# A change to a kernel

A Trainium2 kernel in Tile for eight cores. Each change is traced through the code before it is run; then its result is given, and at the end why.

## The inputs

From the reference program:

~~~python
D_MODEL = 2048
BATCH = 1
SEQ = 256
DEPTH = 2
HEAD_DIM = 64
SGU_WIDTH = D_MODEL // 2
N_SGU_HEADS = SGU_WIDTH // HEAD_DIM
SGU_HEAD_DIM = SGU_WIDTH // N_SGU_HEADS
CHUNK = 128
ATTN_WIDTH = D_MODEL - SGU_WIDTH
N_Q_HEADS = ATTN_WIDTH // HEAD_DIM
N_KV_HEADS = 4
GROUP = N_Q_HEADS // N_KV_HEADS
WINDOW = 128
BLOCK = 128
NUM_BUCKETS = 32
MAX_DISTANCE = 128
IN_WIDTH = 2 * SGU_WIDTH + N_Q_HEADS * HEAD_DIM + 2 * N_KV_HEADS * HEAD_DIM
D_FF = -(-8 * D_MODEL // (3 * 256)) * 256
EPS = 1e-6
NEG_INF = -1e30
kernel_name = "hybrid_sgu_swa_sink_trunk"
_drawn_inputs = setup_float32
def setup_float32(seed: int = 0) -> dict:
    key = jax.random.key(0)
    ks = jax.random.split(key, 20)
    f32 = jnp.float32
    nrm = lambda k, shape, sc: jax.random.normal(k, shape, f32) * sc
    gain = lambda k, shape: 1.0 + 0.02 * jax.random.normal(k, shape, f32)
    return {
        "x": jax.random.normal(ks[0], (BATCH, SEQ, D_MODEL), f32),
        "rel_bias": nrm(ks[1], (NUM_BUCKETS, N_Q_HEADS), 0.1),
        "norm1_g": gain(ks[2], (DEPTH, D_MODEL)),
        "w_in": nrm(ks[3], (DEPTH, D_MODEL, IN_WIDTH), D_MODEL ** -0.5),
        "sgu_norm_g": gain(ks[4], (DEPTH, N_SGU_HEADS, SGU_HEAD_DIM)),
        "sgu_w": nrm(ks[5], (DEPTH, N_SGU_HEADS, CHUNK, CHUNK), CHUNK ** -0.5),
        "sgu_b": gain(ks[6], (DEPTH, N_SGU_HEADS, CHUNK)),
        "q_norm_g": gain(ks[7], (DEPTH, HEAD_DIM)),
        "k_norm_g": gain(ks[8], (DEPTH, HEAD_DIM)),
        "sinks": nrm(ks[9], (DEPTH, N_Q_HEADS), 0.5),
        "out_norm_a": gain(ks[10], (DEPTH, SGU_WIDTH)),
        "out_norm_b": gain(ks[11], (DEPTH, ATTN_WIDTH)),
        "w_out": nrm(ks[12], (DEPTH, D_MODEL, D_MODEL), D_MODEL ** -0.5),
        "norm2_g": gain(ks[13], (DEPTH, D_MODEL)),
        "w_gate": nrm(ks[14], (DEPTH, D_MODEL, D_FF), D_MODEL ** -0.5),
        "w_up": nrm(ks[15], (DEPTH, D_MODEL, D_FF), D_MODEL ** -0.5),
        "w_down": nrm(ks[16], (DEPTH, D_FF, D_MODEL), D_FF ** -0.5),
    }
def setup_float32(seed=0):
    import zlib
    import numpy as np
    out = dict(_drawn_inputs(seed))
    spreads = {}
    factors = {'sgu_norm_g': 7.437,
     'sgu_b': 4.959,
     'q_norm_g': 4.72,
     'k_norm_g': 4.646,
     'out_norm_a': 3.962,
     'out_norm_b': 3.755,
     'norm2_g': 3.852,
     'sinks': 5.55}
    for name, (base, spread) in spreads.items():
        noise = np.random.default_rng([zlib.crc32(name.encode()), seed]).standard_normal(out[name].shape)
        drawn = base * np.exp(spread * noise) if base else spread * noise
        out[name] = __import__('jax').numpy.asarray(drawn.astype(out[name].dtype))
    for name, factor in factors.items():
        out[name] = (out[name] * factor).astype(out[name].dtype)
    return out
def setup_inputs():
    return {k: jnp.asarray(v).astype(jnp.bfloat16) for k, v in setup_float32(0).items()}
~~~

## The kernel

This version passes the check below. Parts that the changes do not touch are left out, as marked.

~~~python
import math
import ml_dtypes
import numpy as np
import concourse.bass as bass
from concourse import mybir
BF = mybir.dt.bfloat16
F32 = mybir.dt.float32
F16 = mybir.dt.float16
I32 = mybir.dt.int32
ACT = mybir.ActivationFunctionType
ALU = mybir.AluOpType
AX = mybir.AxisListType
NCORE = 8
D = 2048
KC = 16
DEPTH = 2
FF = 704
FG = ((0, 384), (384, 320))
EPS = 1e-6
NEG = -1e30
GRP = [list(range(8))]
RS_K, RS_M, RS_A, RS_B = 0.5904024839401245, 1594403072.0, -2.0283148808302176, 1.8489747711995892
# ... lines 23 to 38 left out
def _bucket(n):
    n = np.maximum(n, 0)
    nf = np.maximum(n, 1).astype(np.float32)
    large = 16 + (np.log(nf / np.float32(16)) / np.float32(math.log(8.0)) * np.float32(16)).astype(np.int32)
    return np.where(n < 16, n, np.minimum(large, 31))
def _onehot():
    oh = np.zeros((33, 384), np.float32)
    oh[32, :] = NEG
    for i in range(128, 256):
        oh[32, i] = 0.0
        oh[int(_bucket(np.array([255 - i]))[0]), i] = 1.0
    return oh.astype(ml_dtypes.bfloat16)
def kernel(tc, ins, outs):
# ... lines 52 to 58 left out
    scr = nc.dram_tensor("rb_scr", [2, 384], BF)
    pid = nc.sync.partition_id()
    gpid = nc.gpsimd.partition_id()
    import contextlib
    with contextlib.ExitStack() as st:
        const = st.enter_context(tc.sbuf_pool(name="const", bufs=1))
        wp = st.enter_context(tc.sbuf_pool(name="wp", bufs=1))
        sb = st.enter_context(tc.sbuf_pool(name="sb", bufs=1))
        pz = st.enter_context(tc.psum_pool(name="pz", bufs=1))
        ptp = st.enter_context(tc.psum_pool(name="ptp", bufs=2))
        pde = st.enter_context(tc.psum_pool(name="pde", bufs=4))
        xin = []
        for b in range(2):
            xt = const.tile([128, D], BF, name=f"xin{b}")
            xin.append(xt)
        xres = [const.tile([128, 256], F32, name=f"xres{b}") for b in range(2)]
        xown = [const.tile([128, 256], BF, name=f"xown{b}") for b in range(2)]
        win = [wp.tile([128, KC, 512], BF, name=f"win{l}") for l in range(1)] * 2
        wo = [wp.tile([128, KC, 256], BF, name=f"wo{l}") for l in range(1)] * 2
        wg1 = wp.tile([128, KC, 320], BF, name="wg_1")
        wu1 = wp.tile([128, KC, 320], BF, name="wu_1")
        wg = [[wp.tile([128, KC, 384], BF, name=f"wg{l}_0"), wg1] for l in range(2)]
        wu = [[wp.tile([128, KC, 384], BF, name=f"wu{l}_0"), wu1] for l in range(2)]
        wd = [wp.tile([128, 6, D], BF, name="wd")] * 2
        kvo = (pid // 2) * 64
        loads = []
        def wdma(out, in_, depth=5):
            d = nc.sync.dma_start(out=out, in_=in_)
            if depth and len(loads) >= depth:
                tc.add_manual_dep(
                    d.ins, loads[-depth].ins.name,
                    mybir.DependencyInfo(mybir.DependencyClass.Sync, mybir.DependencyReason.DATA),
                    reason="bounded prefetch",
                )
            loads.append(d)
        def load_win(l, part, depth=5):
            w = ins["w_in"][l]
            for q in range(4):
                cs = slice(4 * q, 4 * q + 4)
                rows_ = w[512 * q : 512 * q + 512, :]
                rows_ = rows_.rearrange("(c p) n -> p c n", p=128)
                pieces = (
                    ((0, pid * 128 + 2048, 128), (128, kvo + 3072, 64), (192, kvo + 3328, 64)),
                    ((256, pid * 128, 128), (384, pid * 128 + 1024, 128)),
                )[part]
                for dst, off, n in pieces:
                    wdma(win[l][:, cs, dst : dst + n], rows_[:, :, bass.ds(off, n)], depth)
        def load_wo(l, depth=5):
            w = ins["w_out"][l].rearrange("(c p) n -> p c n", p=128)
            for q in range(4):
                cs = slice(4 * q, 4 * q + 4)
                wdma(wo[l][:, cs, :], w[:, cs, :], depth)
        def load_gu(l, groups=(0, 1)):
            for g in groups:
                o, n = FG[g]
                for w, t in (("w_gate", wg), ("w_up", wu)):
                    src = ins[w][l].rearrange("(c p) n -> p c n", p=128)
                    for q in range(8):
                        cs = slice(2 * q, 2 * q + 2)
                        wdma(t[l][g][:, cs, :], src[:, cs, o : o + n])
        def load_wd(l):
            if l == 0:
                nc.gpsimd.memset(wd[l][64:128, 5, :], 0.0)
            for k in range(6):
                n = 128 if k < 5 else 64
                for hf in range(2):
                    wdma(
                        wd[l][0:n, k, 1024 * hf : 1024 * hf + 1024],
                        ins["w_down"][l][128 * k : 128 * k + n, 1024 * hf : 1024 * hf + 1024],
                    )
        nc.scalar.preload_act_table(ACT.Gelu)
        def load_x(b):
            for hf in range(2):
                nc.sync.dma_start(
                    out=xin[b][:, 1024 * hf : 1024 * hf + 1024],
                    in_=x_in[0, 128 * b : 128 * b + 128, 1024 * hf : 1024 * hf + 1024],
                )
        load_x(0)
        load_win(0, 0, 0)
        load_win(0, 1, 0)
        sw = const.tile([128, 4, 128], BF, name="sw")
        mask = const.tile([128, 128], BF, name="mask")
        gs = const.tile([128, 4, 64], BF, name="gs")
        nc.sync.dma_start(out=sw[:], in_=ins["sgu_w"][:, :, :, :].rearrange("l h t s -> t (l h) s"))
        nc.sync.dma_start(out=mask[:], in_=c_mask[:, :])
        nc.sync.dma_start(
            out=gs[:].rearrange("p a d -> p (a d)"),
            in_=ins["sgu_norm_g"][:, :, :].rearrange("l h d -> (l h d)").unsqueeze(0).to_broadcast([128, 256]),
        )
        load_x(1)
        for b in range(2):
            nc.sync.dma_start(out=xown[b][:], in_=x_in[0, 128 * b : 128 * b + 128, bass.ds(pid * 256, 256)])
        load_wo(0, 0)
        load_gu(0)
        ident = const.tile([128, 128], BF, name="ident")
        nc.scalar.dma_start(out=ident[:], in_=c_ident[:, :])
        identh = const.tile([128, 128], F16, name="identh")
        nc.vector.tensor_copy(identh[:], ident[:])
        rows0 = const.tile([16, 128], BF, name="rows0")
        nc.scalar.dma_start(out=rows0[:], in_=ins["norm1_g"][0].rearrange("(c p) -> c p", p=128))
        oh = const.tile([33, 384], BF, name="oh")
        nc.gpsimd.dma_start(out=oh[:], in_=c_oh[:, :])
        relb = const.tile([33, 2], BF, name="relb")
        nc.vector.memset(relb[:], 1.0)
        nc.gpsimd.dma_start(out=relb[0:32, :], in_=ins["rel_bias"][:, :])
        rows = const.tile([18, 128], BF, name="rows")
        for h in range(2):
            nc.gpsimd.dma_start(out=rows[10:12, 64 * h : 64 * h + 64], in_=ins["q_norm_g"][:, :])
            nc.gpsimd.dma_start(out=rows[12:14, 64 * h : 64 * h + 64], in_=ins["k_norm_g"][:, :])
        nc.gpsimd.dma_start(
            out=rows[0:2, :], in_=ins["norm1_g"][1, bass.ds(gpid * 256, 256)].rearrange("(c p) -> c p", p=128)
        )
        nc.gpsimd.dma_start(out=rows[2:6, :], in_=ins["norm2_g"][:, :].rearrange("l (c p) -> (l c) p", p=128))
        nc.gpsimd.dma_start(out=rows[6:8, :], in_=ins["out_norm_a"][:, :])
        nc.gpsimd.dma_start(out=rows[8:10, :], in_=ins["out_norm_b"][:, :])
        nc.gpsimd.dma_start(out=rows[14:18, :], in_=ins["sgu_b"][:, :, :].rearrange("l h t -> (l h) t"))
        anti = const.tile([128, 128], BF, name="anti")
        nc.gpsimd.dma_start(out=anti[:], in_=c_anti[:, :])
        snk = const.tile([128, 4], BF, name="snk")
        nc.gpsimd.dma_start(
            out=snk[:], in_=ins["sinks"][:, :].rearrange("l h -> (l h)").unsqueeze(0).to_broadcast([128, 4])
        )
        G = const.tile([128, 34], F32, name="G")
        gs8 = const.tile([128, 4, 64], F32, name="gs8")
        nsnk = const.tile([128, 4], F32, name="nsnk")
        rbs = const.tile([2, 384], BF, name="rbs")
        T = const.tile([128, 2, 256], BF, name="T")
        wT = const.tile([128, 4, 128], BF, name="wT")
        SQD = math.sqrt(float(D))
        def constants():
            yield "at", 3500
            yield "pe", 16
            pg0 = ptp.tile([128, 16], BF, name="pg0", tag="tp")
            nc.tensor.transpose(pg0[:], rows0[:], ident[0:16, 0:16])
            yield "dve", 90
            nc.vector.tensor_scalar(out=G[:, 0:16], in0=pg0[:], scalar1=SQD, scalar2=None, op0=ALU.mult)
            yield "at", 5600
            yield "pe", 384
            prb = ptp.tile([2, 384], F32, name="prb", tag="tp")
            nc.tensor.matmul(prb[:], lhsT=relb[:], rhs=oh[:], start=True, stop=True)
            yield "act", 1000
            nc.scalar.copy(rbs[:], prb[:])
            nc.scalar.dma_start(out=scr[:, :], in_=rbs[:])
            yield "at", 9300
            yield "act", 400
            nc.scalar.dma_start(out=T[:], in_=bass.AP(scr, 0, [[1, 128], [384, 2], [1, 256]]))
            yield "at", 11000
            yield "pe", 18
            pg = ptp.tile([128, 18], BF, name="pg", tag="tp")
            nc.tensor.transpose(pg[:], rows[:], ident[0:18, 0:18])
            yield "dve", 450
            nc.vector.tensor_copy(G[:, 16:34], pg[:])
            nc.vector.tensor_scalar(out=G[:, 16:22], in0=G[:, 16:22], scalar1=SQD, scalar2=None, op0=ALU.mult)
            nc.vector.tensor_scalar(out=G[:, 22:26], in0=G[:, 22:26], scalar1=32.0, scalar2=None, op0=ALU.mult)
            nc.vector.tensor_scalar(out=G[:, 28:30], in0=G[:, 28:30], scalar1=8.0, scalar2=None, op0=ALU.mult)
            yield "set", "G"
            yield "at", 17700
            yield "pe", 512
            pw = ptp.tile([128, 4, 128], BF, name="pw", tag="tp")
            for i in range(4):
                nc.tensor.transpose(pw[:, i, :], sw[:, i, :], ident[:])
            yield "dve", 620
            nc.vector.tensor_tensor(out=wT[:], in0=pw[:], in1=mask[:].unsqueeze(1).to_broadcast([128, 4, 128]), op=ALU.mult)
            yield "dve", 70
            nc.vector.tensor_scalar(out=nsnk[:], in0=snk[:], scalar1=-1.0, scalar2=None, op0=ALU.mult)
            nc.gpsimd.tensor_scalar(out=gs8[:], in0=gs[:], scalar1=8.0, scalar2=None, op0=ALU.mult)
            yield "set", "W"
            yield "at", 21500
            for b in range(2):
                nc.gpsimd.tensor_copy(xres[b][:], xown[b][:])
            yield "set", "xres"
        qTz = [const.tile([128, 2, 128], F16, name=f"qTz{b}") for b in range(2)]
        hbuf = [const.tile([128, 768], BF, name=f"h{b}") for b in range(2)]
        for b in range(2):
            nc.gpsimd.memset(qTz[b][:], 0.0)
            nc.gpsimd.memset(hbuf[b][:, 704:768], 0.0)
        mixs = [const.tile([128, 260], BF, name=f"mixs{b}") for b in range(2)]
        xs = [const.tile([128, 258], F16, name=f"xs{b}") for b in range(2)]
        part = xin
        rA = [const.tile([128, NCORE, 260], BF, name=f"rA{b}") for b in range(2)]
        rD = [const.tile([128, NCORE, 256], BF, name=f"rD{b}") for b in range(2)]
        rX = [const.tile([128, NCORE, 258], F16, name=f"rX{b}") for b in range(2)]
        fin = [const.tile([128, 256], BF, name=f"fin{b}") for b in range(2)]
        xT0 = [const.tile([128, KC, 128], F16, name=f"xT0_{b}") for b in range(2)]
        rF = [t[:].bitcast(BF).rearrange("p c t -> p (c t)").rearrange("p (r f) -> p r f", r=NCORE) for t in xT0]
        kT = [const.tile([128, 256], F16, name=f"kT{l}") for l in range(2)]
        vb = [[const.tile([128, 64], BF, name=f"vb{l}{b}") for b in range(2)] for l in range(2)]
        def rstd(dst, src, n, eps=None):
            w = src.shape[1]
            xh = sb.tile([128, w], F32, name="nxh", bufs=6)
            y = sb.tile([128, w], F32, name="ny", bufs=4)
            t = sb.tile([128, w], F32, name="nt", bufs=4)
            yield "dve", 80
            nc.vector.tensor_scalar(
                out=xh[:], in0=src, scalar1=float(n * EPS) if eps is None else eps, scalar2=RS_K, op0=ALU.add, op1=ALU.mult
            )
            yield "dve", 70
            nc.vector.tensor_scalar(
                out=y[:].bitcast(I32), in0=xh[:].bitcast(I32), scalar1=-0.5, scalar2=RS_M, op0=ALU.mult, op1=ALU.add
            )
            if w == 1:
                yield "dve", 130
                nc.vector.scalar_tensor_tensor(out=t[:], in0=y[:], scalar=y[:], in1=xh[:], op0=ALU.mult, op1=ALU.mult)
            else:
                yield "dve", 70
                nc.vector.tensor_tensor(out=t[:], in0=y[:], in1=y[:], op=ALU.mult)
                yield "dve", 70
                nc.vector.tensor_tensor(out=t[:], in0=t[:], in1=xh[:], op=ALU.mult)
            yield "dve", 70
            nc.vector.scalar_tensor_tensor(out=xh[:], in0=t[:], scalar=RS_A, in1=t[:], op0=ALU.add, op1=ALU.mult)
            yield "dve", 70
            nc.vector.scalar_tensor_tensor(out=dst, in0=xh[:], scalar=RS_B, in1=y[:], op0=ALU.add, op1=ALU.mult)
        scl = [const.tile([128, 1], F32, name=f"scl{b}") for b in range(2)]
        eps = [const.tile([128, 1], F32, name=f"eps{b}") for b in range(2)]
        def set_eps(b):
            nc.vector.tensor_scalar(
                out=eps[b][:], in0=scl[b][:], scalar1=scl[b][:], scalar2=float(D * EPS), op0=ALU.mult, op1=ALU.mult
            )
        def xstat(b):
            ss = sb.tile([128, 1], F32, name=f"ss{b}", bufs=2)
# ... lines 279 to 281 left out
            r = sb.tile([128, 1], F32, name=f"r{b}", bufs=2)
            yield from rstd(r[:], ss[:], D, eps=eps[b][:])
            e64 = sb.tile([128, 1], F32, name=f"e64{b}", bufs=2)
# ... lines 285 to 289 left out
            nc.vector.tensor_tensor(out=scl[b][:], in0=scl[b][:], in1=r[:], op=ALU.mult)
            yield "dve", 130
            set_eps(b)
            return r, e64
        st0 = [const.tile([128, 1], F32, name=f"st0_{b}") for b in range(2)]
        hT = [const.tile([128, 6, 128], BF, name=f"hT{b}") for b in range(2)]
        XT_AT = (2800, 18500)
        QKV_AT = [5700, 7400, 8900, 10100]
        UV_AT = [12000, 13800, 15300, 16700]
        EXCH = 2600
        def start(b):
            yield "at", XT_AT[b]
            sh = sb.tile([128, 4], F32, name="sh", bufs=2)
            jk = rD[b][:].rearrange("p r f -> p (r f)")
            def sq_act(i):
                cs = slice(512 * i, 512 * i + 512)
                yield "act", 520
                nc.scalar.activation(jk[:, cs], xin[b][:, cs], ACT.Square, accum_out=sh[:, i : i + 1])
            def sq_dve(i):
                cs = slice(512 * i, 512 * i + 512)
                yield "dve", 600
                nc.vector.scalar_tensor_tensor(
                    out=jk[:, cs], in0=xin[b][:, cs], scalar=1.0, in1=xin[b][:, cs],
                    op0=ALU.mult, op1=ALU.mult, accum_out=sh[:, i : i + 1],
                )
            def second():
                yield "at", XT_AT[b] + 950
                yield from sq_dve(3)
                yield "set", ("sq", b)
            yield "spawn", second()
            yield from sq_act(0)
            yield from sq_act(1)
            yield "at", XT_AT[b] + 950
            yield from sq_act(2)
            yield "wait", ("sq", b)
            yield "dve", 70
            nc.vector.tensor_reduce(out=st0[b][:], in_=sh[:], axis=AX.X, op=ALU.add)
            yield from rstd(scl[b][:], st0[b][:], D)
            dg = [sb.tile([128, 128], BF, name=f"dg{i}", bufs=2) for i in range(2)]
            yield "dve", 100
            nc.vector.tensor_scalar(out=dg[0][:], in0=ident[:], scalar1=scl[b][:], scalar2=None, op0=ALU.mult)
            yield "dve", 130
            nc.vector.scalar_tensor_tensor(
                out=dg[1][:], in0=ident[:], scalar=scl[b][:], in1=dg[0][:], op0=ALU.mult, op1=ALU.subtract
            )
            for q in range(4):
                yield "pe", 1024
                if b == 0 and q == 2:
                    px = pz.tile([128, 4, 128], F32, name="px", tag="z1")
                elif b == 0 and q == 3:
                    px = pde.tile([128, 4, 128], F32, name="px", tag="de")
                else:
                    px = ptp.tile([128, 4, 128], F32, name="px", tag="tp")
                for i in range(4):
                    c = 4 * q + i
                    for h in range(2):
                        nc.tensor.matmul(
                            px[:, i, :], lhsT=xin[b][:, 128 * c : 128 * c + 128], rhs=dg[h][:], start=(h == 0), stop=(h == 1)
                        )
                yield "spawn", xt_part(b, q, px)
        def xt_part(b, q, px):
            def on_act(i0):
                yield "act", 251 * (4 - i0)
                for i in range(i0, 4):
                    c = 4 * q + i
                    nc.scalar.activation(xT0[b][:, c, :], px[:, i, :], ACT.Copy, scale=G[:, c : c + 1])
            def on_dve(n):
                yield "dve", 150 * n
                nc.vector.tensor_tensor(
                    out=xT0[b][:, 4 * q : 4 * q + n, :],
                    in0=px[:, 0:n, :],
                    in1=G[:, 4 * q : 4 * q + n].unsqueeze(2).to_broadcast([128, n, 128]),
                    op=ALU.mult,
                )
# ... lines 364 to 371 left out
        def lhs_x(b, l, c):
            if l == 0:
                return xT0[b][:, c, :]
            return rX[b][:, c // 2, (c % 2) * 128 : (c % 2) * 128 + 128]
        def stage_ab(cc, sem, l, b):
            r, e64 = 1.0, None
            rr = {}
            if l:
                def stats():
                    rr["r"], rr["e"] = yield from xstat(b)
                    yield "set", ("r", l, b)
                yield "spawn", stats()
            early = l == 0 and b == 1
            if not early:
                yield "acq", "z"
            zs = [None, None]
            def mm(i, q):
                if zs[i] is None:
                    pool, tag = (pde, "de") if early else (pz, f"z{i}")
                    zs[i] = pool.tile([128, 512], F32, name=f"z{i}", tag=tag)
                for c in range(4 * q, 4 * q + 4):
                    nc.tensor.matmul(
                        zs[i][:, 0:256], lhsT=lhs_x(b, l, c), rhs=win[l][:, c, 256 * i : 256 * i + 256],
                        start=(c == 0), stop=(c == KC - 1),
                    )
            for q in range(4):
                if l == 0:
                    yield "wait", ("xt", b, q)
                    yield "at", QKV_AT[q]
                yield "pe", 4 * 256
                mm(0, q)
            if l:
                yield "wait", ("r", l, b)
                r, e64 = rr["r"][:], rr["e"][:]
            if not early:
                yield "spawn", attention(l, b, zs[0], r, e64)
            for q in range(4):
                if l == 0:
                    yield "at", UV_AT[q]
                yield "pe", 4 * 256
                mm(1, q)
            if b == 1 and l + 1 < DEPTH:
                load_win(l + 1, 0)
                load_win(l + 1, 1)
            if not early:
                yield "rel", "z"
            else:
                yield "wait", ("mix", 0, 0)
                yield "spawn", attention(l, b, zs[0], r, e64)
            yield from sgu(l, b, zs[1], r)
            yield "wait", ("attn", l, b)
            mx = mixs[b]
            cc.remote_dma_broadcast_einops(
                rA[b][:].bitcast(F32), mx[:].bitcast(F32), remote_sem=sem, repeat="R p f -> S p R f"
            )
            cc.wait_inc(sem, 16, acquire=[rA[b][:]])
            yield "set", ("mix", l, b)
            yield "d", EXCH
        def attention(l, b, z, r, e64):
            mx = mixs[b]
            stats = mx[:, 256:260].bitcast(F32)
            s3 = sb.tile([128, 3], F32, name="s3", bufs=2)
            j3 = sb.tile([128, 192], BF, name="j3q", bufs=2)
            yield "act", 700
            for h in (2, 0, 1):
                nc.scalar.activation(
                    j3[:, 64 * h : 64 * h + 64], z[:, 64 * h : 64 * h + 64], ACT.Square, accum_out=s3[:, h : h + 1]
                )
            nc.scalar.activation(vb[l][b][:], z[:, 192:256], ACT.Copy, scale=r)
            r3 = sb.tile([128, 3], F32, name="r3", bufs=2)
            yield from rstd(r3[:], s3[:], 64, eps=e64)
            qn = sb.tile([128, 4, 64], F16, name="qn", bufs=2)
            yield "dve", 460
            nc.vector.tensor_scalar(
                out=qn[:, 2:4, :],
                in0=z[:, 128:192].unsqueeze(1).to_broadcast([128, 2, 64]),
                scalar1=r3[:, 2:3],
                scalar2=None,
                op0=ALU.mult,
            )
            nc.vector.tensor_tensor(
                out=qn[:, 0:2, :],
                in0=z[:, 0:128].rearrange("p (h d) -> p h d", d=64),
                in1=r3[:, 0:2].unsqueeze(2).to_broadcast([128, 2, 64]),
                op=ALU.mult,
            )
            if l == 0:
                yield "wait", "G"
            yield "pe", 256
            tq = ptp.tile([128, 256], F16, name="tq", tag="tp")
            nc.tensor.transpose(tq[:, 128:256], qn[:, 2:4, :].rearrange("p h d -> p (h d)"), identh[:])
            nc.tensor.transpose(tq[:, 0:128], qn[:, 0:2, :].rearrange("p h d -> p (h d)"), identh[:])
            def k_part():
                yield "dve", 192
                nc.vector.tensor_scalar(
                    out=kT[l][:, 128 * b : 128 * b + 128], in0=tq[:, 128:256], scalar1=G[:, 28 + l : 29 + l], scalar2=None, op0=ALU.mult
                )
                yield "set", ("kv", l, b)
            yield "spawn", k_part()
            yield "act", 500
            for h in range(2):
                ps = slice(64 * h, 64 * h + 64)
                nc.scalar.activation(qTz[b][ps, h, :], tq[ps, 0:128], ACT.Copy, scale=G[ps, 26 + l : 27 + l])
            for j in range(b + 1):
                yield "wait", ("kv", l, j)
            if l == 0:
                yield "wait", "W"
            nk = 128 * (b + 1)
            yield "pe", 4 * nk
            sc = ptp.tile([128, 2, 256], F32, name="sc", tag="tp")
            scv = sc[:, :, 0:nk]
            nc.tensor.matmul(scv, lhsT=anti[:], rhs=T[:, :, 256 - nk : 256], start=True, stop=False, skip_group_check=True)
            for h in range(2):
                nc.tensor.matmul(
                    sc[:, h, 0:nk], lhsT=qTz[b][:, h, :], rhs=kT[l][:, 0:nk], start=False, stop=(h == 1), skip_group_check=True
                )
            nm = sb.tile([128, 2], F32, name="nm", bufs=2)
            yield "dve", 331 + 267 * b
            nc.vector.tensor_reduce(out=nm[:], in_=scv, axis=AX.X, op=ALU.max, negate=True)
            nm2 = sb.tile([128, 2], F32, name="nm2", bufs=2)
            yield "dve", 71
            nc.vector.tensor_tensor(out=nm2[:], in0=nm[:], in1=nsnk[:, 2 * l : 2 * l + 2], op=ALU.min)
            es = sb.tile([128, 2], F32, name="es", bufs=2)
            den = sb.tile([128, 2], F32, name="den", bufs=2)
            P = sb.tile([128, 2, 256], BF, name="P", bufs=2)
            def sink_part():
                yield "dve", 71
                nc.vector.tensor_tensor(out=es[:], in0=nm2[:], in1=nsnk[:, 2 * l : 2 * l + 2], op=ALU.subtract)
                yield "act", 95, "exp"
                nc.scalar.activation(es[:], es[:], ACT.Exp)
                yield "set", ("exp", l, b)
                yield "wait", ("P", l, b)
                yield "dve", 71
                nc.vector.tensor_tensor(out=rd[:], in0=den[:], in1=es[:], op=ALU.add)
                yield "dve", 81
                nc.vector.reciprocal(rd[:], rd[:])
                yield "set", ("rd", l, b)
            rd = sb.tile([128, 2], F32, name="rd", bufs=2)
            if l == 0 and b == 0:
                yield "wait", "gelu00"
            yield "act", 690 + 210 * b, "exp"
            for h in range(2):
                nc.scalar.activation(
                    P[:, h, 0:nk], sc[:, h, 0:nk], ACT.Exp, bias=nm2[:, h : h + 1], accum_out=den[:, h : h + 1]
                )
            yield "set", ("P", l, b)
            yield "spawn", sink_part()
            yield "pe", 256 * (b + 1)
            tp = ptp.tile([128, 2, 2, 128], BF, name="tpP", tag="tp")
            PT = sb.tile([128, 2, 2, 128], BF, name="PT", bufs=2)
            for h in range(2):
                for j in range(b + 1):
                    nc.tensor.transpose(tp[:, h, j, :], P[:, h, 128 * j : 128 * j + 128], ident[:])
            yield "dve", 198 + 133 * b
            nc.vector.tensor_copy(PT[:, :, 0 : b + 1, :], tp[:, :, 0 : b + 1, :])
            yield "pe", 128 * (b + 1)
            pv = ptp.tile([128, 2, 64], F32, name="pv", tag="tp")
            for h in range(2):
                for j in range(b + 1):
                    nc.tensor.matmul(
                        pv[:, h, :], lhsT=PT[:, h, j, :], rhs=vb[l][j][:], start=(j == 0), stop=(j == b)
                    )
            yield "wait", ("rd", l, b)
            ob = sb.tile([128, 2, 64], BF, name="ob", bufs=2)
            yield "dve", 202
            nc.vector.tensor_tensor(out=ob[:], in0=pv[:], in1=rd[:].unsqueeze(2).to_broadcast([128, 2, 64]), op=ALU.mult)
            yield "spawn", norm_part(("sb", l, b), ob, stats[:, 1:2])
            yield "pe", 128
            tb = ptp.tile([128, 128], BF, name="tb", tag="tp")
            nc.tensor.transpose(tb[:], ob[:].rearrange("p h d -> p (h d)"), ident[:])
            yield "dve", 192
            nc.vector.tensor_scalar(
                out=mx[:, 128:256], in0=tb[:], scalar1=G[:, 24 + l : 25 + l], scalar2=None, op0=ALU.mult
            )
            yield "wait", ("sb", l, b)
            yield "set", ("attn", l, b)
        def norm_part(tok, o, dst):
            j1 = sb.tile([128, 128], BF, name="j1", bufs=2)
            yield "act", 300
            nc.scalar.activation(j1[:], o[:].rearrange("p h d -> p (h d)"), ACT.Square, accum_out=dst)
            yield "set", tok
        def sgu(l, b, z, r):
            mx = mixs[b]
            stats = mx[:, 256:260].bitcast(F32)
            uv = sb.tile([128, 256], BF, name=f"uv{b}")
            s2 = sb.tile([128, 2], F32, name="s2", bufs=2)
            j0 = sb.tile([128, 128], BF, name="j0", bufs=2)
            yield "act", 700, "gelu"
            nc.scalar.activation(uv[:, 128:256], z[:, 128:256], ACT.Gelu, scale=r)
            for h in range(2):
                nc.scalar.activation(
                    j0[:, 64 * h : 64 * h + 64], uv[:, 128 + 64 * h : 192 + 64 * h], ACT.Square, accum_out=s2[:, h : h + 1]
                )
            def u_part():
                yield "act", 158, "gelu"
                nc.scalar.activation(uv[:, 0:128], z[:, 0:128], ACT.Gelu, scale=r)
            yield "spawn", u_part()
            if l == 0 and b == 0:
                yield "set", "gelu00"
            rv = sb.tile([128, 2], F32, name="rv", bufs=2)
            yield from rstd(rv[:], s2[:], 64)
            if l == 0:
                yield "wait", "W"
            vn = sb.tile([128, 2, 64], BF, name="vn", bufs=2)
            yield "dve", 390
            for h in range(2):
                nc.vector.scalar_tensor_tensor(
                    out=vn[:, h, :], in0=uv[:, 128 + 64 * h : 192 + 64 * h], scalar=rv[:, h : h + 1],
                    in1=gs8[:, 2 * l + h, :], op0=ALU.mult, op1=ALU.mult,
                )
            yield "pe", 128
            pg2 = ptp.tile([128, 128], F32, name="pgate", tag="tp")
            for h in range(2):
                nc.tensor.matmul(pg2[:, 64 * h : 64 * h + 64], lhsT=wT[:, 2 * l + h, :], rhs=vn[:, h, :], start=True, stop=True)
            oa = sb.tile([128, 2, 64], BF, name="oa", bufs=2)
            yield "dve", 390
            for h in range(2):
                nc.vector.scalar_tensor_tensor(
                    out=oa[:, h, :], in0=pg2[:, 64 * h : 64 * h + 64], scalar=G[:, 30 + 2 * l + h : 31 + 2 * l + h],
                    in1=uv[:, 64 * h : 64 * h + 64], op0=ALU.add, op1=ALU.mult,
                )
            yield "spawn", norm_part(("sa", l, b), oa, stats[:, 0:1])
            yield "pe", 128
            ta = ptp.tile([128, 128], BF, name="ta", tag="tp")
            nc.tensor.transpose(ta[:], oa[:].rearrange("p h d -> p (h d)"), ident[:])
            yield "dve", 192
            nc.vector.tensor_scalar(
                out=mx[:, 0:128], in0=ta[:], scalar1=G[:, 22 + l : 23 + l], scalar2=None, op0=ALU.mult
            )
            yield "wait", ("sa", l, b)
        def send_x(cc, sem, b, xb, gcol, then=None):
            def sq_part():
                j3 = sb.tile([128, 256], BF, name="j3", bufs=2)
                yield "act", 400
                nc.scalar.activation(j3[:], xb[:], ACT.Square, accum_out=xs[b][:, 256:258].bitcast(F32))
                yield "set", ("sx", b, gcol)
            yield "spawn", sq_part()
            yield "pe", 256
            tx = ptp.tile([128, 2, 128], F16, name="tx", tag="tp")
# ... lines 611 to 618 left out
            )
            yield "wait", ("sx", b, gcol)
            cc.remote_dma_broadcast_einops(
                rX[b][:].bitcast(F32), xs[b][:].bitcast(F32), remote_sem=sem, repeat="R p f -> S p R f"
# ... lines 623 to 630 left out
        def stage_c(cc, sem, l, b):
            ss = sb.tile([128, 2], F32, name="ssab", bufs=2)
            rab = sb.tile([128, 2], F32, name="rab", bufs=2)
            rs = sb.tile([128, 1], F32, name="rs", bufs=2)
            def stats():
                yield "dve", 85
                nc.vector.tensor_reduce(
                    out=ss[:], in_=rA[b][:, :, 256:260].bitcast(F32).rearrange("p r s -> p s r"), axis=AX.X, op=ALU.add
                )
                yield from rstd(rab[:], ss[:], 1024)
                yield "dve", 70
                nc.vector.tensor_tensor(out=rs[:], in0=rab[:, 1:2], in1=scl[b][:], op=ALU.mult)
                yield "set", ("rab", l, b)
            yield "spawn", stats()
            yield "acq", "z"
            ys = [pz.tile([128, 512], F32, name=f"y{i}", tag=f"z{i}") for i in range(2)]
            t1 = sb.tile([128, 256], F32, name="t1", bufs=2)
            t2 = sb.tile([128, 256], F32, name="t2", bufs=1)
            def half0():
                yield "wait", ("rab", l, b)
                if l == 0:
                    yield "wait", "xres"
                yield "dve", 396
                nc.vector.scalar_tensor_tensor(
                    out=t1[:], in0=ys[0][:, 0:256], scalar=rab[:, 0:1], in1=xres[b][:], op0=ALU.mult, op1=ALU.add
                )
                yield "dve", 263
                nc.vector.tensor_scalar(out=t2[:], in0=t1[:], scalar1=scl[b][:], scalar2=None, op0=ALU.mult)
                yield "set", ("t2", l, b)
# ... lines 660 to 675 left out
            yield "rel", "z"
            yield "wait", ("t2", l, b)
            xb = sb.tile([128, 256], F16, name="xb", bufs=2)
            yield "dve", 396
# ... lines 680 to 688 left out
        def stage_d(l, b):
            rr = {}
            def stats():
                r, _ = yield from xstat(b)
                rh = sb.tile([128, 1], F32, name="rh", bufs=4)
                yield "dve", 70
                nc.vector.tensor_scalar(out=rh[:], in0=r[:], scalar1=0.5, scalar2=None, op0=ALU.mult)
                rr["r"], rr["rh"] = r, rh
                yield "set", ("rd", l, b, "d")
            yield "spawn", stats()
            for g, (o, n) in enumerate(FG):
                pgt = pde.tile([128, 512], F32, name="pgt", tag="de")
                put = pde.tile([128, 512], F32, name="put", tag="de")
# ... lines 702 to 714 left out
        warmt = const.tile([128, 512], BF, name="warmt")
        nc.vector.memset(warmt[:], 0.0)
        def silu_part(l, b, g, pt, rr, n):
            yield "wait", ("rd", l, b, "d")
            r, rh = rr["r"], rr["rh"]
            sg = sb.tile([128, 384], F32, name="sg", bufs=2)
            gr = sb.tile([128, 384], F32, name="gr", bufs=1)
# ... lines 722 to 731 left out
        def h_part(l, b, g, put, o, n):
            yield "wait", ("sg", l, b, g)
            yield "dve", 469
            nc.vector.tensor_tensor(out=hbuf[b][:, o : o + n], in0=put[:, 0:n], in1=sgs[l, b, g][:, 0:n], op=ALU.mult)
            yield "set", ("h", l, b, g)
        def stage_e(cc, sem, l, b):
            pd = [None] * 4
            def mm(n, ks):
                if pd[n] is None:
                    pd[n] = pde.tile([128, 512], F32, name="pd", tag="de")
                for kk in ks:
                    nc.tensor.matmul(
                        pd[n][:], lhsT=hT[b][:, kk, :], rhs=wd[l][:, kk, 512 * n : 512 * n + 512],
                        start=(kk == 0), stop=(kk == 5),
                    )
            def th_group(g):
                yield "wait", ("h", l, b, g)
                yield "pe", 384
                th = ptp.tile([128, 3, 128], BF, name="th", tag="tp")
                for j in range(3):
                    nc.tensor.transpose(th[:, j, :], hbuf[b][:, 384 * g + 128 * j : 384 * g + 128 * j + 128], ident[:])
                yield "act", 480
                nc.scalar.copy(hT[b][:, 3 * g : 3 * g + 3, :], th[:])
                yield "set", ("hT", l, b, g)
            yield "spawn", th_group(0)
            yield "spawn", th_group(1)
            yield "wait", ("hT", l, b, 0)
            for n in range(4):
                yield "pe", 1536
                mm(n, (0, 1, 2))
            yield "wait", ("hT", l, b, 1)
            def evac(n):
                dst = part[b][:, 512 * n : 512 * n + 512]
                if n % 2 == 0:
                    yield "act", 620
                    nc.scalar.copy(dst, pd[n][:])
                else:
                    yield "dve", 598
                    nc.vector.tensor_copy(dst, pd[n][:])
                yield "set", ("part", l, b, n)
# ... lines 772 to 779 left out
            for n in range(4):
                yield "wait", ("part", l, b, n)
            cc.remote_dma_broadcast_einops(
                rD[b][:], part[b][:].rearrange("p (s f) -> p s f", s=8), remote_sem=sem, rearrange="R p S f -> S p R f"
# ... lines 784 to 786 left out
        def stage_f(cc, sem, l, b):
            last = l + 1 == DEPTH
            if not last:
                t3 = sb.tile([128, 256], F32, name="t3", bufs=2)
                nc.gpsimd.tensor_scalar(out=t3[:], in0=xres[b][:], scalar1=scl[b][:], scalar2=None, op0=ALU.mult)
            yield "pe", 2048
            pf = ptp.tile([128, 256], F32, name="pf", tag="tp")
            for q in range(NCORE):
                nc.tensor.matmul(pf[:], lhsT=ident[:], rhs=rD[b][:, q, :], start=(q == 0), stop=(q == NCORE - 1))
            if not last:
                xb = sb.tile([128, 256], F16, name="xb", bufs=2)
# ... lines 798 to 811 left out
        def chain(cc, sems, b):
            yield from start(b)
            if b == 0:
                yield "wait", ("xt", 0, 2)
            if b == 1:
                load_wd(0)
            for l in range(DEPTH):
                yield from stage_ab(cc, next(sems), l, b)
                yield from stage_c(cc, next(sems), l, b)
                yield "bulk", 1
                yield "acq", "de"
                yield from stage_d(l, b)
                yield from stage_e(cc, next(sems), l, b)
                yield from stage_f(cc, next(sems), l, b)
        def warm():
            scratch = pde.tile([128, 512], F32, name="scratch", tag="de")
            yield "at", 300
            while not done.get("x"):
                yield "pe", 512
                nc.tensor.matmul(scratch[:], lhsT=warmt[:, 0:128], rhs=warmt[:], start=True, stop=True)
        def drive(chains):
            th = [dict(g=c, c=(0, 1, -1, 2)[i], ready=0.0, bulk=2 * (i == 3), want=None, tok=None, step=None) for i, c in enumerate(chains)]
            free = {"pe": 0.0, "act": 0.0, "dve": 0.0}
            held, toks, table = {}, {}, "gelu"
            while th:
                best = None
                for n, x in enumerate(th):
                    if held.get(x["want"], x["c"]) != x["c"] or (x["tok"] is not None and x["tok"] not in toks):
                        continue
                    at = x["ready"] if x["tok"] is None else max(x["ready"], toks[x["tok"]])
                    if x["want"]:
                        at = max(at, toks.get(("free", x["want"]), 0.0))
                    if x["step"] is None:
                        key = (at, 0, 0, 0, n)
                    else:
                        key = (max(at, free[x["step"][0]]), 1, x["bulk"], x["c"], n)
                    if best is None or key < best[0]:
                        best = (key, x, at)
                assert best is not None, [(x["c"], x["want"], x["tok"]) for x in th]
                _, x, at = best
                x["ready"] = at
                x["tok"] = None
                if x["want"]:
                    held[x["want"]] = x["c"]
                    x["want"] = None
                if x["step"] is not None:
                    eng, cost, *tab = x["step"]
                    t0 = max(at, free[eng])
                    if eng == "pe":
                        free[eng] = t0 + cost / (1.2 if t0 < 8500 else 1.95)
                        x["ready"], x["lag"] = free[eng], 80
                    else:
                        if tab and tab[0] != table:
                            t0 = max(t0, free[eng] + 1283)
                            table = tab[0]
# ... lines 867 to 894 left out
                elif a == "set":
                    toks[d] = x["ready"]
                elif a == "wait":
                    x["tok"] = d
        shared = [t[:] for g in (rA, rD, rX, xT0) for t in g]
        with tc.collective(replica_groups=GRP, shared_outs=shared, sems=16) as cc:
            it = iter(cc.sems)
            sems = [[next(it) for _ in range(8)] for _ in range(2)]
            E = mybir.EngineType
# ... lines 904 to 908 left out
~~~

## The check

Each version is built for the chip and then run in the instruction-level simulator with its race detector on. The run must end, and the outputs must be finite and agree with the reference within bounds. A version can fail by a data race, a semaphore race, a deadlock, NaN or inf, wrong values, a read of memory that it has not written, or a refusal by the build. The simulator fills memory that was never written with NaN and refuses most reads of bytes that still belong to an earlier tile. Tile gives a tile its slot at its first write; tiles of one tag take their slots in the order in which the code first writes them, while other ready work may be reordered; a deadlock over slots is found when the kernel is built.

## Change 1, to the kernel above

~~~diff
--- before.py
+++ after.py
@@ -82,7 +82,7 @@
         wd = [wp.tile([128, 6, D], BF, name="wd")] * 2
         kvo = (pid // 2) * 64
         loads = []
-        def wdma(out, in_, depth=5):
+        def wdma(out, in_, depth=4):
             d = nc.sync.dma_start(out=out, in_=in_)
             if depth and len(loads) >= depth:
                 tc.add_manual_dep(
@@ -135,6 +135,7 @@
                 )
         load_x(0)
         load_win(0, 0, 0)
+        load_x(1)
         load_win(0, 1, 0)
         sw = const.tile([128, 4, 128], BF, name="sw")
         mask = const.tile([128, 128], BF, name="mask")
@@ -145,7 +146,6 @@
             out=gs[:].rearrange("p a d -> p (a d)"),
             in_=ins["sgu_norm_g"][:, :, :].rearrange("l h d -> (l h d)").unsqueeze(0).to_broadcast([128, 256]),
         )
-        load_x(1)
         for b in range(2):
             nc.sync.dma_start(out=xown[b][:], in_=x_in[0, 128 * b : 128 * b + 128, bass.ds(pid * 256, 256)])
         load_wo(0, 0)
@@ -212,7 +212,7 @@
             nc.vector.tensor_scalar(out=G[:, 22:26], in0=G[:, 22:26], scalar1=32.0, scalar2=None, op0=ALU.mult)
             nc.vector.tensor_scalar(out=G[:, 28:30], in0=G[:, 28:30], scalar1=8.0, scalar2=None, op0=ALU.mult)
             yield "set", "G"
-            yield "at", 17700
+            yield "at", 19200
             yield "pe", 512
             pw = ptp.tile([128, 4, 128], BF, name="pw", tag="tp")
             for i in range(4):
@@ -227,10 +227,8 @@
             for b in range(2):
                 nc.gpsimd.tensor_copy(xres[b][:], xown[b][:])
             yield "set", "xres"
-        qTz = [const.tile([128, 2, 128], F16, name=f"qTz{b}") for b in range(2)]
         hbuf = [const.tile([128, 768], BF, name=f"h{b}") for b in range(2)]
         for b in range(2):
-            nc.gpsimd.memset(qTz[b][:], 0.0)
             nc.gpsimd.memset(hbuf[b][:, 704:768], 0.0)
         mixs = [const.tile([128, 260], BF, name=f"mixs{b}") for b in range(2)]
         xs = [const.tile([128, 258], F16, name=f"xs{b}") for b in range(2)]
@@ -241,7 +239,7 @@
         fin = [const.tile([128, 256], BF, name=f"fin{b}") for b in range(2)]
         xT0 = [const.tile([128, KC, 128], F16, name=f"xT0_{b}") for b in range(2)]
         rF = [t[:].bitcast(BF).rearrange("p c t -> p (c t)").rearrange("p (r f) -> p r f", r=NCORE) for t in xT0]
-        kT = [const.tile([128, 256], F16, name=f"kT{l}") for l in range(2)]
+        qk = [[const.tile([128, 2, 128], F16, name=f"qk{l}{b}") for b in range(2)] for l in range(2)]
         vb = [[const.tile([128, 64], BF, name=f"vb{l}{b}") for b in range(2)] for l in range(2)]
         def rstd(dst, src, n, eps=None):
             w = src.shape[1]
@@ -293,10 +291,10 @@
             return r, e64
         st0 = [const.tile([128, 1], F32, name=f"st0_{b}") for b in range(2)]
         hT = [const.tile([128, 6, 128], BF, name=f"hT{b}") for b in range(2)]
-        XT_AT = (2800, 18500)
+        XT_AT = (2800, 11000)
         QKV_AT = [5700, 7400, 8900, 10100]
-        UV_AT = [12000, 13800, 15300, 16700]
-        EXCH = 2600
+        UV_AT = [13500, 15300, 16800, 18200]
+        EXCH = 3300
         def start(b):
             yield "at", XT_AT[b]
             sh = sb.tile([128, 4], F32, name="sh", bufs=2)
@@ -416,7 +414,6 @@
             if not early:
                 yield "rel", "z"
             else:
-                yield "wait", ("mix", 0, 0)
                 yield "spawn", attention(l, b, zs[0], r, e64)
             yield from sgu(l, b, zs[1], r)
             yield "wait", ("attn", l, b)
@@ -461,17 +458,12 @@
             tq = ptp.tile([128, 256], F16, name="tq", tag="tp")
             nc.tensor.transpose(tq[:, 128:256], qn[:, 2:4, :].rearrange("p h d -> p (h d)"), identh[:])
             nc.tensor.transpose(tq[:, 0:128], qn[:, 0:2, :].rearrange("p h d -> p (h d)"), identh[:])
-            def k_part():
-                yield "dve", 192
-                nc.vector.tensor_scalar(
-                    out=kT[l][:, 128 * b : 128 * b + 128], in0=tq[:, 128:256], scalar1=G[:, 28 + l : 29 + l], scalar2=None, op0=ALU.mult
-                )
-                yield "set", ("kv", l, b)
-            yield "spawn", k_part()
-            yield "act", 500
-            for h in range(2):
-                ps = slice(64 * h, 64 * h + 64)
-                nc.scalar.activation(qTz[b][ps, h, :], tq[ps, 0:128], ACT.Copy, scale=G[ps, 26 + l : 27 + l])
+            yield "dve", 335
+            nc.vector.tensor_tensor(
+                out=qk[l][b][:], in0=tq[:].rearrange("p (s t) -> p s t", s=2),
+                in1=G[:, 26 + l : 29 + l : 2].unsqueeze(2).to_broadcast([128, 2, 128]), op=ALU.mult,
+            )
+            yield "set", ("kv", l, b)
             for j in range(b + 1):
                 yield "wait", ("kv", l, j)
             if l == 0:
@@ -482,9 +474,12 @@
             scv = sc[:, :, 0:nk]
             nc.tensor.matmul(scv, lhsT=anti[:], rhs=T[:, :, 256 - nk : 256], start=True, stop=False, skip_group_check=True)
             for h in range(2):
-                nc.tensor.matmul(
-                    sc[:, h, 0:nk], lhsT=qTz[b][:, h, :], rhs=kT[l][:, 0:nk], start=False, stop=(h == 1), skip_group_check=True
-                )
+                hs = slice(64 * h, 64 * h + 64)
+                for j in range(b + 1):
+                    nc.tensor.matmul(
+                        sc[:, h, 128 * j : 128 * j + 128], lhsT=qk[l][b][hs, 0, :], rhs=qk[l][j][hs, 1, :],
+                        start=False, stop=(h == 1 and j == b), skip_group_check=True,
+                    )
             nm = sb.tile([128, 2], F32, name="nm", bufs=2)
             yield "dve", 331 + 267 * b
             nc.vector.tensor_reduce(out=nm[:], in_=scv, axis=AX.X, op=ALU.max, negate=True)
@@ -565,6 +560,9 @@
             def u_part():
                 yield "act", 158, "gelu"
                 nc.scalar.activation(uv[:, 0:128], z[:, 0:128], ACT.Gelu, scale=r)
+                if l == 0 and b == 0:
+                    yield "act", 0, "exp"
+                    nc.scalar.preload_act_table(ACT.Exp)
             yield "spawn", u_part()
             if l == 0 and b == 0:
                 yield "set", "gelu00"
@@ -827,8 +825,8 @@
             scratch = pde.tile([128, 512], F32, name="scratch", tag="de")
             yield "at", 300
             while not done.get("x"):
-                yield "pe", 512
-                nc.tensor.matmul(scratch[:], lhsT=warmt[:, 0:128], rhs=warmt[:], start=True, stop=True)
+                yield "pe", 256
+                nc.tensor.matmul(scratch[:, 0:256], lhsT=warmt[:, 0:128], rhs=warmt[:, 0:256], start=True, stop=True)
         def drive(chains):
             th = [dict(g=c, c=(0, 1, -1, 2)[i], ready=0.0, bulk=2 * (i == 3), want=None, tok=None, step=None) for i, c in enumerate(chains)]
             free = {"pe": 0.0, "act": 0.0, "dve": 0.0}
~~~

### Trace

1. The hunks in diff order.
 - `wdma` default depth goes 5 to 4 (DMA ordering only).
 - `load_x(1)` moves between the two `load_win(0, …)` parts (`xin[1]`).
 - The `constants` time for `pw` goes 17700 to 19200 (tag `tp`).
 - `qTz` and its memset are removed.
 - `kT` is replaced by `qk[l][b]`, [128, 2, 128] F16.
 - `XT_AT`, `UV_AT` and `EXCH` change (emission order).
 - The early chain loses `yield "wait", ("mix", 0, 0)`.
 - `k_part` and the two ACT copies become one DVE multiply from `tq` into `qk`.
 - The score matmuls become 64-row slices into `sc`.
 - An Exp table preload is added in `u_part`.
 - `warm` writes 256 columns of `scratch` instead of 512.

2. Prefetch depth. `load_win` and `load_wo` pass their own depth, so only `load_gu` and `load_wd` see 4. The edge then points at `loads[-4]`, an earlier DMA on the same issuing engine. Each edge goes backwards in issue order, so no cycle arises.

3. Moved `load_x(1)`. It writes `xin[1]`, first read by `sq_act(0)` of `start(1)`, now emitted from time 11000. Tile tracks that write and read on the tile itself, so the earlier emission time costs only waiting.

4. Space. Removed: `qTz`, 2 × 512 B, and `kT`, 2 × 512 B, giving 2048 B per partition. Added: `qk`, 4 × 512 B, giving 2048 B. The sum is unchanged.

5. The new scale. `G[:, 26 + l : 29 + l : 2]` gives columns 26 and 28 for l = 0, and 27 and 29 for l = 1. `G[:, 16:34]` holds `rows` 0 to 17, so 26 and 27 are the q gains (rows 10, 11) and 28 and 29 the k gains (rows 12, 13), already multiplied by 8. `tq[:, 0:128]` is q and `tq[:, 128:256]` is k, so s = 0 takes the q gain and s = 1 the k gain. The DVE operation has one PSUM input, `tq`, one SBUF input, and an SBUF output; that is legal.

6. Who writes `qk` before its read? For b = 1, j runs over 0 and 1. `qk[l][0]` and `qk[l][1]` are each written whole by their own chain, and `("kv", l, j)` is awaited for each j. Keeping four tiles means b = 1 never overwrites k of b = 0. No unwritten bytes are read.

7. Arithmetic of the new scores. In the old form `qTz` held head h on rows 64h to 64h+63 and zeros elsewhere, against all 128 rows of `kT`. Now `hs` is 0:64 or 64:128. `qn[:, 2:4, :]` holds k twice, so both halves of the transposed k carry the same head. The contraction over 64 rows gives the old sum without its zeros. For b = 1 the column blocks are 0:128 and 128:256 per head. The values are right if the writes land.

8. Accumulation bits. `sc` is [128, 2, 256] F32, 512 × 4 = 2048 B, one bank. The anti-diagonal matmul with start clears the bank's bits and sets those of `scv`. All later ones use `start=False` and add. For b = 0 there are two, for b = 1 four, with stop only at h = 1, j = b. The flags are in order.

9. Can the score matmuls overlap on the array? The order for b = 0 is:
 - anti, 128 rows, into `sc` columns 0:128 of both heads;
 - h = 0 with `qk[l][0][0:64, 0, :]`, rows 0–63;
 - h = 1 with `qk[l][0][64:128, 0, :]`, rows 64–127.
 
 The operands start at partitions 0 and 64, so the last two are different row tiles of the array. The Trainium skill's TensorE page says small-K matmuls in distinct row groups run concurrently, with starts a few ns apart. Both write M = 128 partitions, hence all four quadrants, of the single bank of `sc`; h = 0 goes to byte 0 and h = 1 to byte 1024. Disjoint columns do not help: the skill's PSUM page states that TensorE writes from different row tiles into one bank × quadrant at once raise a collision or give wrong sums, and that software must synchronise them.

10. Does any line order h = 0 before h = 1? Both are on the tensor engine, inside one `yield "pe", 4 * nk` step, with no DVE or ACT instruction between. Tile gives two TensorE instructions into one bank queue order only, which is not enough across row tiles. For b = 1 the adjacent pair is (h = 0, j = 1) and (h = 1, j = 0): rows 0–63 into columns 128:256 and rows 64–127 into columns 256:384, the same bank. The pattern recurs for l = 0, 1 and b = 0, 1. The removed `qTz` zeros made every score matmul 128 rows, hence one row tile; that protection is gone. This stands as an unordered bank conflict.

11. Removed `("mix", 0, 0)` wait. Attention of b = 1 still waits on `("kv", 0, 0)` and `"W"`. Its `z` tiles sit in `pde` (4 slots: `scratch`, `px`, `z0`, `z1`), and `px` frees when its copies end. Chain 1's attention and sgu need `ptp` only, and no longer need chain 0 to finish.

 Could both `ptp` slots hold `sc` tiles that wait for each other? `sc` of chain 0 is read by the max and by Exp, the latter emitted after `"gelu00"`, which comes from `z1` and asks for no `ptp` slot. `sc` of chain 1 needs only DVE and ACT. No cycle is visible; `xt_part` and the end of `drive` are partly left out.

12. Remaining items. The first version's `start(1)` scratch, `jk` in `rD[1]`, is still used before stage E fills it, and Tile sees the local accesses. The Exp preload is an ACT instruction between `u_part`'s Gelu and the Exp, with no memory operand; a later Gelu of chain 1 needs its own table, which the Trainium skill says is loaded before each activation that needs one. `warm` writes and reads only initialised `warmt`; `scratch` is never read.

13. Weighing. Only step 10 leaves a fault, and it sits on every attention block, first at l = 0. It concerns two PE writes from row tiles 0 and 64 into one PSUM bank with nothing between. The doubt is whether the simulator's detector models row-tile overlap. Forecast: the run is expected to be stopped on a PSUM bank conflict between the h = 0 and h = 1 score matmuls.

Verdict before the run: it fails with a data race (chance of passing: 27 in 100).

### Result

The version failed with a data race.

~~~text
concourse.bass_interp.WorkerRaceCondition: Worker process crashed during simulation: 1 (exit code 1), 2 (exit code 1), 3 (exit code 1), 4 (exit code 1), 5 (exit code 1), 6 (exit code 1), 7 (exit code 1), 8 (exit code 1)
Worker 1 raised bass_rust.PsumBankConflict: PSUM bank conflict (core 0): PE WRITE(sc_571) and the earlier PE WRITE(sc_571) both use PSUM bank 3, partitions 0-31, and nothing orders them: the earlier instruction is PE instruction #340 and engine PE is only synchronized with PE instructions through #294. PSUM collision: two Tensor Engine matmuls from different row tiles (stationary operands at SBUF partitions 0 and 64, tiling mode 64x128) write the same PSUM bank quadrant (partitions 0-127 and 0-127) without ordering. The PE array runs different row tiles of one tiling mode concurrently; on trn2 [cut]
Prior Instruction I-573 :  PE Matmult out=[dt.float32@sc_571_set:[[512, 128], [1, 128]]] in=[dt.float16@qk00_249_set+128:[[256, 64], [1, 128]], dt.float16@qk00_249_set:[[256, 64], [1, 128]]] start_tensor_calc=False stop_tensor_calc=False tile_size=(64, 128) tile_position=(0, 0) ldweights=False  layer=timed_kernel
Current Instruction I-574 :  PE Matmult out=[dt.float32@sc_571_set+256:[[512, 128], [1, 128]]] in=[dt.float16@qk00_249_set+16512:[[256, 64], [1, 128]], dt.float16@qk00_249_set+16384:[[256, 64], [1, 128]]] start_tensor_calc=False stop_tensor_calc=True tile_size=(64, 128) tile_position=(64, 0) ldweights=False  update:S[PE_88]+=3 layer=timed_kernel
Prior Instruction Traceback:
File "kernel.py", line 903, in kernel
drive([chain(cc, iter(sems[0]), 0), chain(cc, iter(sems[1]), 1), constants(), warm()])
File "kernel.py", line 869, in drive
a, *d = next(x["g"])
File "kernel.py", line 479, in attention
nc.tensor.matmul(
Current Instruc
~~~

## Trying a fix

Step 10 found this fault. The message's I-573 and I-574 are the h = 0 and h = 1 score matmuls of `qk00`, positions (0, 0) and (64, 0), both in bank 3 through `sc_571`. A repair must put both heads on one row tile. Transposing each head separately onto partitions 0 to 63 does so without zero padding or another bank.

~~~diff
--- before.py
+++ after.py
@@ -240,5 +240,6 @@
         xT0 = [const.tile([128, KC, 128], F16, name=f"xT0_{b}") for b in range(2)]
         rF = [t[:].bitcast(BF).rearrange("p c t -> p (c t)").rearrange("p (r f) -> p r f", r=NCORE) for t in xT0]
-        qk = [[const.tile([128, 2, 128], F16, name=f"qk{l}{b}") for b in range(2)] for l in range(2)]
+        qT = [const.tile([64, 2, 128], F16, name=f"qT{b}") for b in range(2)]
+        kT = [const.tile([64, 256], F16, name=f"kT{l}") for l in range(2)]
         vb = [[const.tile([128, 64], BF, name=f"vb{l}{b}") for b in range(2)] for l in range(2)]
         def rstd(dst, src, n, eps=None):
@@ -456,11 +457,13 @@
                 yield "wait", "G"
             yield "pe", 256
-            tq = ptp.tile([128, 256], F16, name="tq", tag="tp")
-            nc.tensor.transpose(tq[:, 128:256], qn[:, 2:4, :].rearrange("p h d -> p (h d)"), identh[:])
-            nc.tensor.transpose(tq[:, 0:128], qn[:, 0:2, :].rearrange("p h d -> p (h d)"), identh[:])
-            yield "dve", 335
-            nc.vector.tensor_tensor(
-                out=qk[l][b][:], in0=tq[:].rearrange("p (s t) -> p s t", s=2),
-                in1=G[:, 26 + l : 29 + l : 2].unsqueeze(2).to_broadcast([128, 2, 128]), op=ALU.mult,
+            tq = ptp.tile([64, 3, 128], F16, name="tq", tag="tp")
+            for s in (2, 0, 1):
+                nc.tensor.transpose(tq[:, s, :], qn[:, s, :], identh[:])
+            yield "dve", 520
+            nc.vector.tensor_scalar(
+                out=kT[l][:, 128 * b : 128 * b + 128], in0=tq[:, 2, :], scalar1=G[0:64, 28 + l : 29 + l], scalar2=None, op0=ALU.mult
+            )
+            nc.vector.tensor_scalar(
+                out=qT[b][:], in0=tq[:, 0:2, :], scalar1=G[0:64, 26 + l : 27 + l], scalar2=None, op0=ALU.mult
             )
             yield "set", ("kv", l, b)
@@ -475,10 +478,7 @@
             nc.tensor.matmul(scv, lhsT=anti[:], rhs=T[:, :, 256 - nk : 256], start=True, stop=False, skip_group_check=True)
             for h in range(2):
-                hs = slice(64 * h, 64 * h + 64)
-                for j in range(b + 1):
-                    nc.tensor.matmul(
-                        sc[:, h, 128 * j : 128 * j + 128], lhsT=qk[l][b][hs, 0, :], rhs=qk[l][j][hs, 1, :],
-                        start=False, stop=(h == 1 and j == b), skip_group_check=True,
-                    )
+                nc.tensor.matmul(
+                    sc[:, h, 0:nk], lhsT=qT[b][:, h, :], rhs=kT[l][:, 0:nk], start=False, stop=(h == 1), skip_group_check=True
+                )
             nm = sb.tile([128, 2], F32, name="nm", bufs=2)
             yield "dve", 331 + 267 * b
~~~

Every score matmul now has its operands at partition 0, so the writes to `sc` share one row tile and queue order suffices. The anti matmul before h = 0 has the same pairing that the check already passed. `qT` and `kT` take 2048 B per partition, as `qk` did, and `tq` takes 768 B of its bank. New risks are the 64-partition transposes and a later fault from the removed `mix` wait or the left-out lines; neither looks likely. Chance of passing: 82 in 100.

The patched version passed the check.

The run confirms that both heads on partitions 0 to 63 end the conflict with the other hunks in place; none of those was tested alone, and the patched version was not run on a chip. The patch cures the fault. One row tile for both heads is not the only repair, though the text before the run says "must": a PSUM bank for each head, or a wait between the two writes, would also meet the rule. The patch gives up the one DVE multiply for two, adds a transpose, and shares `qT[b]` between layers, so a layer-1 write waits for the layer-0 reads. `qn[:, 3, :]` is still written but no longer read.

## Why change 1 failed

The deciding rule is on the Trainium skill's PSUM page and in the message: two row tiles of one tiling mode may not write one bank quadrant unordered, and disjoint columns do not help. The old kernel was protected by the zero halves of `qTz`, which made each score matmul a 128-row one.

A chip would likely be harmed too: the PSUM page measured error 1004 for such writes at four or more fp32 columns, and here there are 128. This kernel's own chip run: not run.

The trace in hindsight. The forecast before the first run was right; steps 9 and 10 decide the case. One step has false words: step 12, "`warm` writes and reads only initialised `warmt`"; in the printed code `warm` reads `warmt` and writes `scratch[:, 0:256]`. That did not touch the outcome. The result settles step 13's doubt: the detector does model row-tile overlap. Step 11, on the dropped `("mix", 0, 0)` wait, leans partly on left-out lines. The patched version also lacks that wait and ends its run, which supports step 11's finding of no cycle.

To carry over. When a zero-padded 128-row matmul is replaced by two 64-row slices, check which PSUM bank and quadrants each slice's output uses: slices starting at partitions 0 and 64 are different row tiles, and their writes to one bank quadrant need an ordering that the tensor queue does not give.
